# A change to a kernel

A Trainium2 kernel in Tile. Each change is traced through the code before it is run; then its result is given, and at the end why.

## The inputs

From the reference program:

~~~python
D_MODEL = 1024
BATCH = 1
SEQ = 1024
DEPTH = 1
CHUNK = 64
Q_BLOCK = 128
SB_HEADS = 8
SB_HEAD_DIM = 64
SB_WIDTH = SB_HEADS * SB_HEAD_DIM
DA_HEADS = 4
DA_HEAD_DIM = 64
DA_V_DIM = 2 * DA_HEAD_DIM
DA_QK_WIDTH = DA_HEADS * 2 * DA_HEAD_DIM
DA_V_WIDTH = DA_HEADS * DA_V_DIM
D_FF = 2816
N_SUB = 3
EPS = 1e-6
NEG = -1e30
IN_SIZES = (SB_WIDTH, SB_WIDTH, SB_WIDTH, DA_QK_WIDTH, DA_QK_WIDTH, DA_V_WIDTH, D_MODEL, D_MODEL)
IN_WIDTH = sum(IN_SIZES)
IN_SPLITS = tuple(int(v) for v in np.cumsum(IN_SIZES)[:-1])
kernel_name = "hybrid_stickbreak_diffattn_macaron_block"
_drawn_inputs = setup_inputs
def setup_inputs(seed: int = 0) -> dict:
    key = jax.random.key(seed)
    ks = jax.random.split(key, 24)
    f32 = jnp.float32
    def dense(k, shape, fan_in):
        return jax.random.normal(k, shape, f32) * fan_in ** -0.5
    L, D, F = DEPTH, D_MODEL, D_FF
    return {
        "x": jax.random.normal(ks[0], (BATCH, SEQ, D), f32),
        "c": jax.random.normal(ks[1], (BATCH, D), f32),
        "w_ada": dense(ks[2], (L, D, N_SUB * 3 * D), D),
        "b_ada": 0.01 * jax.random.normal(ks[3], (L, N_SUB * 3 * D), f32),
        "norm_pre": 1.0 + 0.05 * jax.random.normal(ks[4], (L, N_SUB, D), f32),
        "norm_post": 1.0 + 0.05 * jax.random.normal(ks[5], (L, N_SUB, D), f32),
        "ffn1_w_gate": dense(ks[6], (L, D, F), D),
        "ffn1_w_up": dense(ks[7], (L, D, F), D),
        "ffn1_w_down": dense(ks[8], (L, F, D), F),
        "w_in": dense(ks[9], (L, D, IN_WIDTH), D),
        "da_lambda_q1": 0.1 * jax.random.normal(ks[10], (L, DA_HEAD_DIM), f32),
        "da_lambda_k1": 0.1 * jax.random.normal(ks[11], (L, DA_HEAD_DIM), f32),
        "da_lambda_q2": 0.1 * jax.random.normal(ks[12], (L, DA_HEAD_DIM), f32),
        "da_lambda_k2": 0.1 * jax.random.normal(ks[13], (L, DA_HEAD_DIM), f32),
        "da_subln": 1.0 + 0.05 * jax.random.normal(ks[14], (L, DA_V_DIM), f32),
        "w_branch_sb": dense(ks[15], (L, SB_WIDTH, D), SB_WIDTH),
        "w_branch_da": dense(ks[16], (L, DA_V_WIDTH, D), DA_V_WIDTH),
        "w_out": dense(ks[17], (L, D, D), D),
        "ffn2_w_gate": dense(ks[18], (L, D, F), D),
        "ffn2_w_up": dense(ks[19], (L, D, F), D),
        "ffn2_w_down": dense(ks[20], (L, F, D), F),
    }
def setup_inputs(seed=0):
    import zlib
    import numpy as np
    out = dict(_drawn_inputs(seed))
    spreads = {}
    factors = {'b_ada': 3.752,
     'da_lambda_q1': 198.08,
     'da_subln': 3.326,
     'da_lambda_q2': 40.2,
     'da_lambda_k2': 8.0}
    for name, (base, spread) in spreads.items():
        noise = np.random.default_rng([zlib.crc32(name.encode()), seed]).standard_normal(out[name].shape)
        drawn = base * np.exp(spread * noise) if base else spread * noise
        out[name] = __import__('jax').numpy.asarray(drawn.astype(out[name].dtype))
    for name, factor in factors.items():
        out[name] = (out[name] * factor).astype(out[name].dtype)
    return out
~~~

## The kernel

This version passes the check below. Parts that the changes do not touch are left out, as marked.

~~~python
import math
from contextlib import ExitStack
import numpy as np
import concourse.bacc as bacc
import concourse.bass as bass
import concourse.tile as tile
from concourse import mybir
from concourse.bass_utils import run_bass_kernel_spmd
from concourse.masks import make_identity
F32 = mybir.dt.float32
F32R = mybir.dt.float32r
BF16 = mybir.dt.bfloat16
AF = mybir.ActivationFunctionType
ALU = mybir.AluOpType
PSUM = bass.MemoryType.PSUM
DRAM = bass.MemoryType.DRAM
P = 128
D = 1024
S = 1024
NK = D // P
NT = S // P
HALF = 512
DFF = 2816
NFF = DFF // P
EPS = 1e-6
NEG = -1e30
DA_HEADS = 4
HD = 64
LAMBDA_INIT = 0.8 - 0.6 * math.exp(-0.3 * 0)
NPAIR = NFF // 2
ROWS = 4
QT = 13
NFIRST = 3
STEPS = ((6, 8, 10), (0, 3, 6, 9), (1, 3, 5, 7), (2, 6, 9), (2, 5, 8), (4, 6, 8))
STG = 6
SB = 6
EXP_LN_TABLE = 6
SCALE = 1.0 / math.sqrt(HD)
def build(ctx, tc, A, out):
    nc = tc.nc
    V, ACT, PE, POOL, SP = nc.vector, nc.scalar, nc.tensor, nc.gpsimd, nc.sync
    const = ctx.enter_context(tc.tile_pool(name="const", bufs=1))
    dram = ctx.enter_context(tc.tile_pool(name="dram", bufs=1, space=DRAM))
    upool = ctx.enter_context(tc.tile_pool(name="upool", bufs=1))
    wpool = ctx.enter_context(tc.tile_pool(name="wpool", bufs=1))
    extra = {}
    mpool = ctx.enter_context(tc.tile_pool(name="mpool", bufs=1))
    ident = const.tile([P, P], F32, name="ident")
    make_identity(nc, ident)
    ones = const.tile([P, P], F32, name="ones")
    V.memset(ones, 1.0)
    colsT = const.tile([P, 128], F32, name="colsT")
    badaT, npreT, npostT = colsT[:, :72], colsT[:, 72:96], colsT[:, 96:120]
    few = const.tile([P, 24], F32, name="few")
    eps, lnb, warm = (few[:, n:n + 1] for n in range(3))
    V.memset(eps, EPS)
    V.memset(lnb, -32.0 * math.log(2.0))
    const.tile([P, 24], F32, name="spare")
    h_dram = [dram.tile([NT, P, D], F32, name=f"h_dram{i}") for i in range(2)]
    def bank_bufs(tag):
        return {"bufs": 6} if tag == "pa" else {}
    c_dram = dram.tile([1, D], F32, name="c_dram")
    def mod_sum(w, c, col, add, scale=1.0):
        return V.tensor_tensor_reduce(out=w, in0=w, in1=c, scale=scale, scalar=add, op0=ALU.mult, op1=ALU.add, accum_out=col)
    def mod_col(mp, j, c, add, scale=None, t=None):
        if t is None:
            t = const.tile([P, NK], F32, name=f"modcol{j}")
        for k in range(NK):
            w = mp.tile([P, D], F32, name="wada", tag="row", bufs=ROWS - 1)
            SP.dma_start(w, A["wada"][j * NK + k])
            mod_sum(w, c, t[:, k:k + 1], add[:, k:k + 1], 1.0 if scale is None else scale[:, k:k + 1])
            yield
        return t
    def pre_cols(i):
        return badaT[:, (3 * i + 1) * NK:(3 * i + 2) * NK], npreT[:, i * NK:(i + 1) * NK]
    def post_cols(i):
        return badaT[:, (3 * i + 2) * NK:(3 * i + 3) * NK], npostT[:, i * NK:(i + 1) * NK]
    def prepare_pre(i):
        add, scale = pre_cols(i)
        return V.scalar_tensor_tensor(add, add, 1.0, scale, ALU.add, ALU.mult)
    def prepare_cols():
        for i in range(3):
            if i > 0:
                prepare_pre(i)
            add, scale = post_cols(i)
            V.tensor_scalar_mul(scale, scale, 1.0 if i == 1 else 0.5)
            V.tensor_mul(add, add, scale)
    def silu_c(mp):
        c = mp.tile([P, D], F32, name="csil", tag="csil")
        SP.dma_start(c, c_dram.broadcast_to([P, D]))
        return c
    def mods(mp, i, c):
        b = yield from mod_col(mp, 3 * i, c, badaT[:, 3 * i * NK:(3 * i + 1) * NK])
        a = yield from mod_col(mp, 3 * i + 1, c, *pre_cols(i))
        ab[i] = a, b
    def mod_gate(mp, i, c):
        wide = mp.tile([P, 32], F32, name=f"gcol{i}", tag="gcol", bufs=1)
        V.memset(wide, 0.0)
        yield from mod_col(mp, 3 * i + 2, c, *post_cols(i), t=wide[:, :NK])
        turned = mp.tile([P, 32], F32, name=f"grow{i}", tag="growT", bufs=1)
        V.transpose(turned, wide)
        row = dram.tile([1, D], F32, name=f"g_dram{i}")
        for b in range(4):
            SP.dma_start(row.rearrange("o (k b c) -> b (o k) c", b=4, c=32)[b], turned[32 * b:32 * b + NK])
        gates[i] = row.broadcast_to([P, D])
    ab, gates = {}, {}
    after = []
    started = []
    made = []
    def split(src, pool=None, tag="ws", bufs=4, eng=V):
        raw = wpool.tile([P, D], F32, name="raw", tag="raw", bufs=2)
        SP.dma_start(raw, src)
        h = (pool or wpool).tile([P, D], F32R, name="wsH", tag=tag + "H", bufs=bufs)
        l = (pool or wpool).tile([P, D], F32R, name="wsL", tag=tag + "L", bufs=bufs)
        made[:] = ACT.copy(h, raw).ins, eng.tensor_sub(l, raw, h.bitcast(F32)).ins
        return h, l
    def rstd_of(src, parts=1):
        junk = mpool.tile([P, D + 64], BF16, name="junk", tag="junk", bufs=1)
        ss = mpool.tile([P, 2], F32, name="ss", tag="ss", bufs=4)
# ... lines 120 to 124 left out
        sq = mpool.tile([P, 1], F32, name="sq", tag="sq", bufs=4)
        ACT.activation(sq, ss[:, 0:1], AF.Sqrt, bias=eps)
        r = mpool.tile([P, 1], F32, name="rs", tag="rs", bufs=4)
        V.reciprocal(r, sq)
        return r
    def u_tile(c, k, half):
        pool = upool if half == 0 else extra["u1"]
        return pool.tile([P, HALF], F32R, name=f"u{c}{k}_{half}", tag=f"u{c}{k}_{half}")
    U, kept = {}, {}
    def pre_norm(src, eng=V):
        r = rstd_of(src)
        if eng is ACT:
            ACT.mul(src, src, r)
        else:
            eng.tensor_scalar_mul(src, src, r)
    def modulate(mp, ps, k, half, ab, mtag="u32", bufs=3, eng=V):
        a, b = ab
        u32 = mp.tile([P, HALF], F32, name="u32", tag=mtag, bufs=bufs)
        ACT.activation(u32, ps, AF.Identity, bias=b[:, k:k + 1], scale=a[:, k:k + 1])
        H, L = u_tile("H", k, half), u_tile("L", k, half)
        V.tensor_copy(H, u32)
        eng.tensor_sub(L, u32, H.bitcast(F32))
        U[k, half] = (H, L)
    def transposed(psum, hn, k, half, tag):
        ps = psum.tile([P, HALF], F32, name="tps", tag=tag, **bank_bufs(tag))
        for q in range(4):
            PE.transpose(ps[:, q * P:(q + 1) * P], hn[4 * half + q][:, k * P:(k + 1) * P], ident)
        return ps
    def transpose_half(mp, psum, hn, half, ab, ks=range(NK), tag="gu", **kw):
        for k in ks:
            modulate(mp, transposed(psum, hn, k, half, tag), k, half, ab, **kw)
            yield
    def mm3(ps, pairs):
        n = len(pairs)
        for i, ((aH, aL), (bH, bL)) in enumerate(pairs):
            PE.matmul(ps, aH, bH, start=i == 0, stop=False)
            PE.matmul(ps, aH, bL, start=False, stop=False)
            PE.matmul(ps, aL, bH, start=False, stop=i == n - 1)
    def wproj(ps, w, half):
        H, L = w
        mm3(ps, [((H[:, k * P:(k + 1) * P], L[:, k * P:(k + 1) * P]), U[k, half]) for k in range(NK)])
    def rstds(pool, srcs):
        n = len(srcs)
        ss = pool.tile([P, 4], F32, name="ss4", tag="ss4", bufs=2)
        for j, src in enumerate(srcs):
            junk = mpool.tile([P, D + 64], BF16, name="junk", tag="junk", bufs=1)
            ACT.activation(junk[:, :D], src, AF.Square, scale=1.0 / 32.0, accum_out=ss[:, j:j + 1])
            yield
        sq = pool.tile([P, 4], F32, name="sq4", tag="sq4", bufs=2)
        ACT.activation(sq[:, :n], ss[:, :n], AF.Sqrt, bias=eps)
        r = pool.tile([P, 4], F32, name="rs4", tag="rs4", bufs=2)
        V.reciprocal(r[:, :n], sq[:, :n])
        return r
    def post_norm_tile(y, g, res, dst, parts=1, tail=False):
        r = rstd_of(y, parts)
        cuts = [slice(0, HALF), slice(HALF, D)] if tail else [slice(0, D)]
        for c in cuts:
            V.scalar_tensor_tensor(y[:, c], y[:, c], r, g[:, c], ALU.mult, ALU.mult)
        for c in cuts:
            V.tensor_add(y[:, c], y[:, c], res[:, c])
            SP.dma_start(dst[:, c], y[:, c])
    def halves(pool, src, tag, bufs, w=HALF, eng=V):
        h = pool.tile([P, w], F32R, name=tag + "H", tag=tag + "H", bufs=bufs)
        l = pool.tile([P, w], F32R, name=tag + "L", tag=tag + "L", bufs=bufs)
        n = src.shape[1]
        h, l = h[:, :n], l[:, :n]
        ACT.copy(h, src)
        eng.tensor_sub(l, src, h.bitcast(F32))
        return h, l
    def take_first(hn, q):
        return V.tensor_sub(hn[q][:, :HALF], hn[4 + q][:, :HALF], hn[q][:, :HALF])
    def half1_blocks(pools, fp, psum, hn, abi, tag, taken=None):
        a, b = abi
        def operands(pool, names):
            for n in names:
                TB[n] = [[pool.tile([P, HALF], F32R, name=f"{n}{hl}", tag=f"{n}{hl}", bufs=4) for _ in range(4)] for hl in "HL"]
# ... lines 201 to 204 left out
        def tile(n):
            return fp.tile([P, HALF], F32, name=n, tag="q", bufs=QT)
        def put(n, j, t):
            h, l = TB[n]
            h, l = h[j], l[j]
            ACT.copy(h, t)
            V.tensor_sub(l, t, h.bitcast(F32))
        def block(n, k, half, scale, bias, tag):
            t = tile(n)
            ACT.activation(t, transposed(psum, hn, k, half, tag), AF.Identity, bias=bias, scale=scale)
            return t
        b22, t2, early = [], [], set()
        for j in range(4):
# ... lines 218 to 223 left out
            if j in kept:
                V.tensor_sub(t2[j], kept.pop(j), t2[j])
                early.add(j)
            yield
        yield
# ... lines 229 to 231 left out
        for j in range(4):
# ... lines 233 to 236 left out
            put("T4", j, t2[j])
# ... lines 238 to 243 left out
    TB = {}
    def first_half(n, j):
        return U[j, 0] if n == "B11" else U[j + 4, 0]
    def product(ps, w, bs, first, blocks=range(4)):
        H, L = w
        for k in blocks:
            ks = slice(k * P, (k + 1) * P)
            bH, bL = bs(k)
            PE.matmul(ps, H[:, ks], bH, start=first and k == 0, stop=False, skip_group_check=not first)
            PE.matmul(ps, H[:, ks], bL, start=False, stop=False, skip_group_check=not first)
            PE.matmul(ps, L[:, ks], bH, start=False, stop=k == 3, skip_group_check=not first)
    class Matrix:
        def __init__(self, fp, psum, src, gate):
            self.fp, self.psum, self.src, self.gate = fp, psum, src, gate
            self.c, self.w, self.parts = {}, None, None
        def load(self, raw=None, **kw):
            wH, wL = self.raw_halves(self.src[:, 0:2], raw, **kw)
            self.w = {"A11": (wH[:, :HALF], wL[:, :HALF]), "A12": (wH[:, HALF:], wL[:, HALF:])}
        def raw_halves(self, src, raw, **kw):
            if raw is None:
                raw = wpool.tile([P, 2, HALF], F32, name="raw", tag="raw", bufs=2)
                SP.dma_start(raw, src)
            self.r1 = raw
            return halves(wpool, raw.rearrange("p a b -> p (a b)"), "ws", 4, D, **kw)
        def sums(self, late, again, tag="s"):
            r1 = self.r1
            if again:
                pool, t = (wpool, "raw") if tag == "s" else (late, "r0")
                r1 = pool.tile([P, 2, HALF], F32, name="raw", tag=t, bufs=2)
                SP.dma_start(r1, self.src[:, 0:2])
            r2 = self.r2 = self.fp.tile([P, 2, HALF], F32, name="raw2", tag="raw2", bufs=2)
            SP.dma_start(r2, self.src[:, 2:4])
            s21 = late.tile([P, 2, HALF], F32, name="s21", tag=tag, bufs=4)
            self.s34 = s34 = late.tile([P, 2, HALF], F32, name="s34", tag=tag, bufs=4)
            V.tensor_add(s21[:, 1], r2[:, 0], r2[:, 1])
            V.tensor_sub(s21[:, 0], s21[:, 1], r1[:, 0])
            H = wpool.tile([P, D], F32R, name="wsH", tag="wsH", bufs=4)
            L = wpool.tile([P, D], F32R, name="wsL", tag="wsL", bufs=4)
# ... lines 282 to 290 left out
        def sums34(self):
            H, L = halves(wpool, self.s34.rearrange("p a b -> p (a b)"), "ws", 4, D)
            self.w["S3"], self.w["S4"] = (H[:, :HALF], L[:, :HALF]), (H[:, HALF:], L[:, HALF:])
        def last(self):
            self.w["A22"] = halves(wpool, self.r2[:, 1], "ws", 4, D)
        def q(self):
            return self.fp.tile([P, HALF], F32, name="q", tag="q", bufs=QT)
        def out(self, n, src):
            if self.gate is None:
                t = src if n != "C21" else self.q()
                ACT.activation(t, src, AF.Silu)
            else:
                t = self.gate.c[n]
                V.tensor_mul(t, src, t)
            self.c[n] = t
        def start_parts(self):
            self.bank = self.psum.tile([P, HALF], F32, name="bank", tag="pa", bufs=6)
            for k in range(4):
                product(self.bank, self.w["A11"], lambda k: first_half("B11", k), True, (k,))
                if k == 3 and not self.held:
                    self.copy11()
                yield
            tag, bufs = self.second
            b = self.psum.tile([P, HALF], F32, name="bank2", tag=tag, bufs=bufs)
            for k in range(4):
                product(b, self.w["A12"], lambda k: first_half("B21", k), True, (k,))
                if k < 3:
                    yield
            if self.c11 is None:
                self.copy11()
            V.tensor_add(self.c11, b, self.c11)
            self.out("C11", self.c11)
        def copy11(self):
            self.c11 = self.q()
            return ACT.copy(self.c11, self.bank)
        second, held, c11 = ("pb", 1), False, None
        def part(self, n=1):
            if self.parts is None:
                if self.w is None:
                    self.load()
                self.parts = self.start_parts()
            for _ in range(n):
                next(self.parts, None)
        def start(self):
            self.part(8)
        def p6(self):
            product(self.bank, self.w["S2"], block_of("T2"), False)
            self.c12 = self.q()
            ACT.copy(self.c12, self.bank)
        def p5(self):
            self.b = self.psum.tile([P, HALF], F32, name="bank2", tag="pb", bufs=1)
            product(self.b, self.w["S1"], block_of("T1"), True)
            self.c22 = self.q()
            self.copied = ACT.copy(self.c22, self.b)
        def p7(self):
            product(self.bank, self.w["S3"], block_of("T3"), False)
            self.added = V.tensor_add(self.c22, self.bank, self.c22)
            self.out("C22", self.c22)
        def p3(self):
            product(self.b, self.w["S4"], block_of("B22"), False)
            V.tensor_add(self.c12, self.b, self.c12)
            self.out("C12", self.c12)
        def p4(self):
            product(self.bank, self.w["A22"], block_of("T4"), False)
            self.out("C21", self.bank)
    def block_of(n):
        H, L = TB[n]
        return lambda k: (H[k], L[k])
    def rest(late, m, between=None):
        m.sums(late, False)
        m.sums34()
        m.last()
        if between is not None:
            between()
        m.p6()
        m.p5()
        m.p7()
        m.p3()
        m.p4()
    def rest_first(late, ms, done):
# ... lines 371 to 382 left out
        for i in range(2, len(ms)):
# ... lines 384 to 388 left out
            if nxt is not None:
                with tc.issue_after(m.copied.ins), tc.issue_after(m.added.ins):
                    nxt.sums(late, True)
            m.p3()
# ... lines 393 to 398 left out
    def hidden(late, c, hs, hd):
        a11, a12, a21, a22 = hs["C11"], hs["C21"], hs["C12"], hs["C22"]
        s21 = late.tile([P, 2, HALF], F32, name="s21", tag="s", bufs=4)
        s34 = late.tile([P, 2, HALF], F32, name="s34", tag="s", bufs=4)
# ... lines 403 to 406 left out
        for n, t in (("A11", a11), ("A12", a12), ("A22", a22)):
            hd[n, c] = dram.tile([P, HALF], F32, name=f"hd_{n}_{c}_{len(hd)}")
# ... lines 409 to 411 left out
    def store_queue(c):
        return POOL if c == NPAIR - 1 else SP
    def both(hd, n0, n1, c, t):
        d = dram.tile([P, 2, HALF], F32, name=f"d_{n0}_{c}")
        hd[n0, c], hd[n1, c] = d[:, 0], d[:, 1]
        store_queue(c).dma_start(d, t)
    def down_sums(fp, late, src, c, hd):
        r1 = wpool.tile([P, 2, HALF], F32, name="raw", tag="raw", bufs=2)
        SP.dma_start(r1, src[:, 0:2])
        r2 = fp.tile([P, 2, HALF], F32, name="raw2", tag="raw2", bufs=2)
        SP.dma_start(r2, src[:, 2:4])
        t21 = late.tile([P, 2, HALF], F32, name="t21", tag="s", bufs=4)
        t34 = late.tile([P, 2, HALF], F32, name="t34", tag="s", bufs=4)
# ... lines 425 to 430 left out
    def ffn(wg, wu, wd, start, pending, steps_fn, per_pair, steps2_fn, i, res_src, dst):
        hd = {}
        with tc.tile_pool(name="ffa", bufs=1, side="left", reuse_waits="tile") as fp, \
                tc.tile_pool(name="ffa_ps", bufs=1, space=PSUM, reuse_waits="tile") as psum:
            mats = {}
            def pair(c):
                g = Matrix(fp, psum, A[wg][c], None)
                mats[c] = g, Matrix(fp, psum, A[wu][c], g)
                return mats[c]
            first = [m for c in range(NFIRST) for m in pair(c)]
            start(fp, psum, first)
            with tc.tile_pool(name="fft", bufs=1, side="left", reuse_waits="tile") as tp, ExitStack() as more:
                pools = [tp]
                later = pending(pools, fp, psum, tag="y")
                for n, m in enumerate(first):
                    m.start()
                    if n:
                        next(later)
                with tc.tile_pool(name="ffs", bufs=1, side="left", reuse_waits="tile") as sp:
                    for m in first[:2]:
                        m.sums(sp, True, "s0")
                    for m in first[:2]:
                        m.sums34()
                pools.append(more.enter_context(tc.tile_pool(name="fft2", bufs=1, side="left", reuse_waits="tile")))
                next(later)
                for m in first[:2]:
                    m.p6()
                first[0].p5()
                for _ in later:
                    pass
                yp.close()
                with tc.tile_pool(name="late", bufs=1, side="right", reuse_waits="tile") as late:
                    steps = steps_fn(late)
                    def follow(n):
                        if n % 2 and n // 2 < NFIRST - 1:
                            hidden(late, n // 2, mats[n // 2][1].c, hd)
                        if n > 1:
                            if n % 2 == 0:
                                down_sums(fp, late, A[wd][n // 2 - 1], n // 2 - 1, hd)
                            for _ in range((per_pair(n // 2) + n % 2) // 2):
                                next(steps, None)
                    rest_first(late, first, follow)
                    for c in range(NFIRST, NPAIR):
                        for second, m in enumerate(pair(c)):
                            if second:
                                down_sums(fp, late, A[wd][c], c, hd)
                            m.start()
                            def between(m=m, c=c):
                                with tc.issue_after(m.summed.ins):
                                    hidden(late, c - 1, mats[c - 1][1].c, hd)
                                    if c == NFIRST + 1:
                                        down_sums(fp, late, A[wd][NFIRST - 1], NFIRST - 1, hd)
                            rest(late, m, None if second else between)
                        for _ in range(per_pair(c)):
                            next(steps, None)
                    hidden(late, NPAIR - 1, mats[NPAIR - 1][1].c, hd)
                    for _ in steps:
                        pass
        open_y()
        with tc.tile_pool(name="ffb0", bufs=1, side="left", reuse_waits="tile") as np_, \
                tc.tile_pool(name="ffb", bufs=1, side="left", reuse_waits="tile") as fp, \
                tc.tile_pool(name="nrm", bufs=1, side="left", reuse_waits="tile") as nrm, \
                tc.tile_pool(name="ffb_ps", bufs=4, space=PSUM, reuse_waits="tile") as psum:
            grow = np_.tile([P, D], F32, name="grow", tag="grow")
# ... lines 495 to 499 left out
            B = {"B11": 0, "B21": 2, "B22": 3}
            loads = []
            after[:] = [loads]
            def raw(n, c, cols=slice(0, HALF)):
                t = fp.tile([P, HALF], F32, name="stg", tag="stg", bufs=STG)[:, cols]
                loads.append(SP.dma_start(t, (A[wd][c][:, B[n]] if n in B else hd[n, c])[:, cols]))
                return t
            def mm(ps, s, t, ts, first, last, check, part=(0, 1, 2)):
                (sH, sL), (tH, tL) = s, t
                for n, (a, b) in enumerate(((sH, tH), (sH, tL), (sL, tH))):
                    if n in part:
                        PE.matmul(ps, a[:, ts], b, start=first and n == 0, stop=last and n == 2, skip_group_check=not check)
            copies = []
            y = [y_tile(t) for t in range(NT)]
            d0, d1 = slice(0, HALF), slice(HALF, D)
            banks = {}
            def finish(t):
                res = np_.tile([P, D], F32, name="res", tag="res", bufs=res_bufs)
                SP.dma_start(res, res_src(t))
                tail = i == 2 and t >= NT - 2
                post_norm_tile(y[t], grow, res, dst(t), 2 if tail else 1, tail)
                if i + 1 in ab:
                    pre_norm(y[t])
            def finish_all(ts):
                res, late = {}, []
                def load_res(t):
                    res[t] = np_.tile([P, D], F32, name="res", tag="res", bufs=res_bufs)
                    SP.dma_start(res[t], res_src(t))
                def moved():
                    with tc.issue_after(loads[-1].ins):
                        while late:
                            late.pop(0)()
# ... lines 532 to 553 left out
            for p, (sn, tn, bk) in enumerate((("A11", "B11", "A"), ("A12", "B21", "B"), ("S2", "T2", "A"), ("S1", "T1", "B"),
                                              ("S4", "B22", "B"), ("S3", "T3", "A"), ("A22", "T4", "A"))):
                if p in (0, 1, 3):
                    banks[bk] = [psum.tile([P, HALF], F32, name="bank" + bk, tag="p" + bk) for _ in range(4)]
# ... lines 558 to 574 left out
                        def block(c, s, t, ms=range(4), **kw):
                            for m in ms:
                                mm(bank[m], s, t, slice(m * P, (m + 1) * P), fresh and c == 0, c == NPAIR - 1, fresh, **kw)
# ... lines 578 to 651 left out
    def open_y():
        ypool[:] = [yp.enter_context(tc.tile_pool(name="ypool", bufs=1, side="right", reuse_waits="tile"))]
    def y_tile(t):
        return ypool[0].tile([P, D], F32, name=f"y{t}", tag=f"y{t}")
    open_y()
    xt = []
    def load_x(t):
        xt.append(y_tile(t))
        SP.dma_start(xt[t], A["x"][t * P:(t + 1) * P, :])
    def start0(fp, psum, mats):
        with tc.tile_pool(name="ff0", bufs=1, side="left", reuse_waits="tile") as sp:
            start0_(sp, fp, psum, mats)
    def start0_(sp, fp, psum, mats):
        ccol = sp.tile([P, NK], F32, name="ccol", tag="ccol")
# ... lines 666 to 669 left out
        SP.dma_start(colsT, A["colsT"])
        with tc.issue_after(silu.ins):
            ACT.activation(warm, eps, AF.Sqrt)
        queued = {}
        def queue(engine, f, *args, **kw):
            with tc.issue_after(queued[engine]) if engine in queued else ExitStack():
                i = f(*args, **kw)
            queued[engine] = i.ins
            return i
        def on_v(f, *args, **kw):
            return queue("V", f, *args, **kw)
        def on_a(f, *args, **kw):
            return queue("A", f, *args, **kw)
        c = sp.tile([P, D], F32, name="csil", tag="csil")
        spread = []
        for h in range(2):
            ps = psum.tile([P, HALF], F32, name="cps", tag="pa", bufs=6)
# ... lines 687 to 689 left out
        acol = const.tile([P, NK], F32, name="acol0")
        bcol = const.tile([P, NK], F32, name="bcol0")
        ab[0] = acol, bcol
        rows, raws = {}, {}
        def load_row(j):
            rows[j] = sp.tile([P, D], F32, name="w0", tag="row", bufs=10)
            SP.dma_start(rows[j], A["wada"][j])
        def load_raw(i):
            raws[i] = sp.tile([P, 2, HALF], F32, name="raw0", tag="raw0", bufs=4)
            SP.dma_start(raws[i], mats[i].src[:, 0:2])
        for k in range(5):
            if k == 4:
# ... lines 702 to 706 left out
        def shift(k):
            return on_v(mod_sum, rows[k], c, bcol[:, k:k + 1], badaT[:, k:k + 1])
        def scale(k):
            add, mul = pre_cols(0)
            return on_v(mod_sum, rows[NK + k], c, acol[:, k:k + 1], add[:, k:k + 1], mul[:, k:k + 1])
        ss = sp.tile([P, NT], F32, name="ss8", tag="ss8")
        sq = sp.tile([P, NT], F32, name="sq8", tag="sq8")
        rs = sp.tile([P, NT], F32, name="rs8", tag="rs8")
        def square(t):
            junk = mpool.tile([P, D + 64], BF16, name="junk", tag="junk", bufs=1)
            on_a(ACT.activation, junk[:, :D], xt[t], AF.Square, scale=1.0 / 32.0, accum_out=ss[:, t:t + 1])
        def root(t0, t1):
            on_a(ACT.activation, sq[:, t0:t1], ss[:, t0:t1], AF.Sqrt, bias=eps)
        def inverse(t0, t1):
            on_v(V.reciprocal, rs[:, t0:t1], sq[:, t0:t1])
        def normed(t, engine):
            if engine is ACT:
                on_a(ACT.mul, xt[t], xt[t], rs[:, t:t + 1])
            else:
                on_v(V.tensor_scalar_mul, xt[t], xt[t], rs[:, t:t + 1])
        def weights(m, raw):
            H, L = (wpool.tile([P, D], F32R, name="ws" + n, tag="ws" + n, bufs=4) for n in "HL")
            m.r1 = raw
            m.w = {n: (H[:, i * HALF:(i + 1) * HALF], L[:, i * HALF:(i + 1) * HALF]) for i, n in enumerate(("A11", "A12"))}
            flat = raw.rearrange("p a b -> p (a b)")
            on_a(ACT.copy, H, flat)
            return lambda: on_v(V.tensor_sub, L, flat, H.bitcast(F32))
        for m in mats[1:3]:
            m.second = "pa", 6
        for m in mats[:4]:
            m.held = True
        for t in range(4):
            square(t)
# ... lines 740 to 747 left out
            else:
                normed(t, ACT)
        low = weights(mats[0], raws[0])
        shift(0)
        scale(0)
        ps = transposed(psum, xt, 0, 0, "y")
        for k in range(NK):
            pool, tag, bufs = (sp, "u32", 3) if k < 4 else (fp, "q", QT)
            u32 = pool.tile([P, HALF], F32, name="u32", tag=tag, bufs=bufs)
            on_a(ACT.activation, u32, ps, AF.Identity, bias=bcol[:, k:k + 1], scale=acol[:, k:k + 1])
            if k + 1 < NK:
                ps = transposed(psum, xt, k + 1, 0, "y")
            H, L = u_tile("H", k, 0), u_tile("L", k, 0)
            on_a(ACT.copy, H, u32)
            if k in (2, 3, 4):
                square(k + 2)
            if k == 6:
                root(4, 7)
            for m in {5: mats[:2], 6: mats[2:3]}.get(k, ()):
                on_a(m.copy11)
            if k == 7:
                inverse(4, 7)
# ... lines 770 to 782 left out
            if k < 2:
                low = weights(mats[k + 1], raws[k + 1])
            U[k, 0] = H, L
            if k >= 4:
# ... lines 787 to 794 left out
            if k == 3:
                load_raw(3)
            for i, m in enumerate(mats[:3]):
                if k < 4 and i <= k:
                    m.part(k + 1 if i == k else 1)
# ... lines 800 to 802 left out
        normed(7, V)
        low = weights(mats[3], raws[3])
        for q in (1, 2, 3, 0):
            on_v(take_first, xt, q)
        low()
        mats[3].part(4)
        started.append(queued["V"])
        SP.dma_start(c_dram, c[0:1, :])
    def start_half(fp, psum, mats):
        pass
    def pending0(pools, fp, psum, tag):
        return half1_blocks(pools, fp, psum, xt, ab[0], tag, xt)
    def steps1(mp):
        with tc.issue_after(started[0]):
            prepare_cols()
        c = silu_c(mp)
        yield from mod_gate(mp, 0, c)
        yield from mods(mp, 1, c)
        yield from mod_gate(mp, 1, c)
    def steps1b(mp):
        yield from mods(mp, 2, silu_c(mp))
    def steps2(mp):
        yield from mod_gate(mp, 2, silu_c(mp))
    def no_steps(mp):
        yield
# ... lines 828 to 832 left out
def mixer(e):
# ... lines 834 to 837 left out
    tc, nc, A, wpool, dram, U = n.tc, n.nc, n.A, n.wpool, n.dram, n.U
    V, ACT, PE, POOL, SP = nc.vector, nc.scalar, nc.tensor, nc.gpsimd, nc.sync
    split, mm3, wproj, ident = n.split, n.mm3, n.wproj, n.ident
    g_d = dram.tile([2, NK, P, S], F32, name="g_d")
    y_d = dram.tile([2, 2, 2, P, 2, HALF], F32, name="y_d")
    stack0, stack = ExitStack(), ExitStack()
    n.extra["u1"] = stack0.enter_context(tc.tile_pool(name="u1", bufs=1, side="left", reuse_waits="tile"))
    with tc.tile_pool(name="mixa", bufs=1, side="left", reuse_waits="tile") as pa, \
            tc.tile_pool(name="mix_ps", bufs=2, space=PSUM, reuse_waits="tile") as psum, stack:
        lo, hi = slice(0, HD), slice(HD, P)
        class Job:
            def __init__(self, srcs):
                self.srcs = srcs
                self.order = (0, 1)
                self.w = None
                self.it = None
            def load(self):
                if self.w is None:
                    self.w = [split(s) for s in self.srcs]
            def step(self):
                if self.it is None:
                    self.load()
                    self.it = self.run()
                return next(self.it, self) is not self
            def product(self, ps, pairs):
                n = len(pairs)
                for i, ((aH, aL), (bH, bL)) in enumerate(pairs):
                    PE.matmul(ps, aH, bH, start=i == 0, stop=False)
                    yield
                    PE.matmul(ps, aH, bL, start=False, stop=False)
                    yield
                    PE.matmul(ps, aL, bH, start=False, stop=i == n - 1)
                    if i < n - 1:
                        yield
            def columns(self, half):
                ps = psum.tile([P, HALF], F32, name="pps", tag="gu")
                H, L = self.w[0]
                yield from self.product(ps, [((H[:, k * P:(k + 1) * P], L[:, k * P:(k + 1) * P]), U[k, half]) for k in range(NK)])
                return ps
            def run(self):
                for half in self.order:
                    yield from self.half(half)
                    yield
        class QJob(Job):
            def __init__(self, block, scale):
                super().__init__([A["win"][block]])
                self.scale = scale
            def half(self, half):
                if half == 0:
                    self.out = pa.tile([P, 2, S], F32R, name="q", tag="q", bufs=2)
                q = self.out
                sl = slice(half * HALF, (half + 1) * HALF)
                ps = yield from self.columns(half)
                for i, (rh, rl) in enumerate(((lo, hi), (hi, lo))):
                    ACT.mul(q[rh, i, sl], ps[rh], self.scale)
                    V.scalar_tensor_tensor(q[rl, i, sl], ps[rh], self.scale, q[rh, i, sl].bitcast(F32), ALU.mult, ALU.subtract)
        class KJob(Job):
            def __init__(self, block):
                super().__init__([A["win"][block]])
            def half(self, half):
                if half == 0:
                    self.out = (pa.tile([P, 2, S], F32R, name="kd", tag="kd", bufs=2),
                                pa.tile([P, 2, S], F32R, name="kl", tag="kl", bufs=2))
                kd, kl = self.out
                sl = slice(half * HALF, (half + 1) * HALF)
                ps = yield from self.columns(half)
                for i, (rh, rl) in enumerate(((lo, hi), (hi, lo))):
                    ACT.copy(kd[rh, i, sl], ps[rh])
                    V.tensor_sub(kl[rh, i, sl], ps[rh], kd[rh, i, sl].bitcast(F32))
                    POOL.tensor_copy(kd[rl, i, sl], kd[rh, i, sl])
                    POOL.tensor_copy(kl[rl, i, sl], kl[rh, i, sl])
        class GateJob(Job):
            def __init__(self, gi, c):
                super().__init__([A["win"][24 + gi * 8 + c]])
                self.dst = g_d[gi, c]
            def half(self, half):
                ps = yield from self.columns(half)
                gt = pa.tile([P, HALF], F32, name="gt", tag="gt", bufs=2)
                ACT.copy(gt, ps)
                SP.dma_start(self.dst[:, half * HALF:(half + 1) * HALF], gt)
        class VJob(Job):
            def __init__(self, branch, c):
                super().__init__([A["wv"][branch, c, kh] for kh in range(2)])
                self.sb = branch == 0
            def half(self, half):
                if half == 0:
                    self.out = pa.tile([P, NT, 4, 2, HD] if self.sb else [P, NT, 2, 256], F32R, name="v", tag="v")
                v = self.out
                for t in range(4 * half, 4 * half + 4):
                    ts = slice((t % 4) * P, (t % 4 + 1) * P)
                    ps = psum.tile([P, HALF], F32, name="vps", tag="z", bufs=3)[:, :256]
# ... lines 929 to 936 left out
                    H, L = (v[:, t, :, 0], v[:, t, :, 1]) if self.sb else (v[:, t, 0], v[:, t, 1])
# ... lines 938 to 947 left out
        def advance(n):
            if n > 0 and keep[0]:
                with tc.issue_after(last_pe[0].ins):
                    advance_(n)
            else:
                advance_(n)
        def advance_(n):
            for _ in range(n):
                while jobs:
                    for j in jobs[:2]:
                        j.load()
                    if jobs[0].step():
                        done[0] += 1
                        break
                    jobs.pop(0)
        def qk(q, k, i, qb, c0, c1):
            z = psum.tile([P, HALF], F32, name="z", tag="z", bufs=3)[:, :c1 - c0]
            qs = slice(qb * P, (qb + 1) * P)
            kd, kl = k
            PE.matmul(z, q[:, i, qs], kd[:, i, c0:c1], start=True, stop=False)
            last_pe[0] = PE.matmul(z, q[:, i, qs], kl[:, i, c0:c1], start=False, stop=True)
            return z
        def pieces(qb):
            L = (qb + 1) * P
            return L, [(c0, min(c0 + HALF, L)) for c0 in range(0, L, HALF)]
        hook = [None]
        def av(w0, w1, j, fill):
            def transpose(g):
                ps = psum.tile([P, 2, 256], F32, name="trp", tag="tr", bufs=2)
# ... lines 977 to 982 left out
                tH = mp.tile([P, 2, 256], F32R, name="tH", tag="tH", bufs=3)
                tL = mp.tile([P, 2, 256], F32R, name="tL", tag="tL", bufs=3)
# ... lines 985 to 988 left out
            def group(low, g, t):
                for i in range(2):
                    kb = 2 * g + i
                    half = kb == 2 * j + 1
                    qs = slice(P, 256) if half else slice(0, 256)
                    mms(low, kb, t[:, i, :P] if half else t[:, i], qs, kb == 2 * j and not low, kb == 1 and low == 1)
            def hooked():
                if hook[0] is not None:
                    hook[0]()
                    hook[0] = None
# ... lines 999 to 1014 left out
        def run_av(it, mms):
            try:
                it.send(mms)
            except StopIteration:
                pass
        def y_dst(branch, k, rows, j):
            return y_d[branch, j // 2, k // 2, rows, k % 2, (j % 2) * 256:(j % 2 + 1) * 256]
        def sb_weights(hp, par, j, q, k, fill):
            ws = []
            for qb in (2 * j, 2 * j + 1):
                L, cuts = pieces(qb)
                be = mp.tile([P, S], F32, name="be", tag="wa", bufs=4)
                f = mp.tile([P, S], F32, name="f", tag="wb", bufs=2)
# ... lines 1028 to 1043 left out
        def sb_out(hp, par, j, it, vt, fill):
            h = 2 * hp + par
            pav = psum.tile([P, HALF], F32, name="pav", tag="av", bufs=1)
            def mms(low, kb, w, qs, first, last):
                PE.matmul(pav[:, qs], vt[:, kb, h % 4].rearrange("p a d -> p (a d)"), w, start=first, stop=last)
            run_av(it, mms)
            y = mp.tile([P, 256], F32, name="ysb", tag="y32", bufs=2)
            ACT.copy(y[:HD], pav[hi, :256])
            V.tensor_add(y[:HD], pav[lo, :256], y[:HD])
            SP.dma_start(y_dst(0, hp, (lo, hi)[par], j), y[:HD])
        def da_weights(h, j, q, k, fill):
            slope = 2.0 ** (-8.0 * (h + 1) / DA_HEADS)
            ws = []
            for qb in (2 * j, 2 * j + 1):
                L, cuts = pieces(qb)
                es, rs = [], []
                for m in range(2):
                    ex = mp.tile([P, S], F32, name="ex", tag="wa" if m == 0 else "wb", bufs=4 if m == 0 else 2)
                    mx = mp.tile([P, 2], F32, name="mx", tag="mx", bufs=4)
# ... lines 1063 to 1067 left out
                    nm = mp.tile([P, 1], F32, name="nm", tag="nm", bufs=4)
# ... lines 1069 to 1071 left out
                    sm = mp.tile([P, 1], F32, name="sm", tag="sm", bufs=4)
                    ACT.activation(ex[:, :L], ex[:, :L], AF.Exp, bias=nm, scale=slope, accum_out=sm)
                    r = mp.tile([P, 1], F32, name="r", tag="r", bufs=4)
# ... lines 1075 to 1077 left out
                r2 = mp.tile([P, 1], F32, name="r2", tag="r2", bufs=4)
# ... lines 1079 to 1083 left out
        def da_out(h, j, it, vt, fill):
            pav = psum.tile([P, HALF], F32, name="pav", tag="av", bufs=1)
            o = pav[:, :256]
            def mms(low, kb, w, qs, first, last):
                cs = slice((h % 2) * P, (h % 2 + 1) * P)
                last_pe[0] = PE.matmul(o[:, qs], vt[:, kb, 0, cs], w, start=first, stop=last)
                if not low:
                    PE.matmul(o[:, qs], vt[:, kb, 1, cs], w, start=False, stop=False)
            run_av(it, mms)
            ms = mp.tile([P, 280], F32, name="ms", tag="ms", bufs=1)[:, :256]
            y = mp.tile([P, 256], F32, name="yda", tag="y32", bufs=2)
# ... lines 1095 to 1097 left out
            pn = psum.tile([P, HALF], F32, name="pn", tag="z", bufs=3)[:, :256]
            PE.matmul(pn, n.ones, ms, start=True, stop=True)
            V.tensor_scalar(ms, pn, 1.0 / P, EPS, ALU.mult, ALU.add)
            ln = mp.tile([P, 256], F32, name="ln", tag="ln", bufs=1)
# ... lines 1102 to 1109 left out
        def qk_jobs(u):
            if u < 4:
                return QJob(u, SCALE), KJob(4 + u)
            h = u - 4
            slope = 2.0 ** (-8.0 * (h + 1) / DA_HEADS)
            return QJob(12 + h, SCALE / slope), KJob(16 + h)
        cur = qk_jobs(0)
        vjob = VJob(0, 0)
        first = [cur[0], cur[1], vjob]
# ... lines 1119 to 1130 left out
        mp = stack.enter_context(tc.tile_pool(name="mixb", bufs=1, side="right", reuse_waits="tile"))
        identb = mp.tile([P, P], BF16, name="identb")
        V.tensor_copy(identb, ident)
        mask_sb = mp.tile([P, P], BF16, name="mask_sb")
        SP.dma_start(mask_sb, A["mask_sb"])
        dist = mp.tile([P, S], F32, name="dist")
        SP.dma_start(dist, A["dist"])
        subT = mp.tile([P, 16], F32, name="subT")[:, :1]
        SP.dma_start(subT, A["subT"])
        subs = mp.tile([P, 1], F32, name="subs")
        V.tensor_scalar_mul(subs, subT, 1.0 - LAMBDA_INIT)
        lam = mp.tile([P, 1], F32, name="lam")
        e2 = []
        for i in range(2):
            lq = mp.tile([P, HD], F32, name=f"lq{i}", tag="lq", bufs=2)
            SP.dma_start(lq, A[f"lq{i + 1}"].broadcast_to([P, HD]))
            lk = mp.tile([P, HD], F32, name=f"lk{i}", tag="lk", bufs=2)
            SP.dma_start(lk, A[f"lk{i + 1}"].broadcast_to([P, HD]))
            V.tensor_mul(lq, lq, lk)
            d = mp.tile([P, 1], F32, name=f"ld{i}")
            V.reduce_sum(d, lq, axis=mybir.AxisListType.X)
            ex = mp.tile([P, 1], F32, name=f"le{i}")
# ... lines 1153 to 1162 left out
        for u in range(8):
# ... lines 1164 to 1184 left out
            def fill(n):
                seen[0] += n * wt[si]
                advance(max(0, min(total, int(total * seen[0] / points)) - done[0]))
            q, k = cur[0].out, cur[1].out
            if u == 7:
                y0 = [pa.tile([P, 2, 2, HALF], F32, name="y0", tag=t, bufs=2) for t in ("q", "kd")]
# ... lines 1191 to 1234 left out
        def y_halves(src, br, kp):
            row = []
            for i in range(2):
                H, L = n.u_tile("H", br * 4 + kp * 2 + i, 1), n.u_tile("L", br * 4 + kp * 2 + i, 1)
                ACT.copy(H, src[:, i])
                V.tensor_sub(L, src[:, i], H.bitcast(F32))
                row.append((H, L))
            return row
        ys0 = [[x for kp in range(2) for x in y_halves(y0[br][:, kp], br, kp)] for br in range(2)]
    n.open_y()
    with stack0, tc.tile_pool(name="mrg", bufs=1, side="left", reuse_waits="tile") as mp, \
            tc.tile_pool(name="mrg_ps", bufs=4, space=PSUM, reuse_waits="tile") as psum:
        hn = []
        grow = mp.tile([P, D], F32, name="grow1", tag="grow")
        SP.dma_start(grow, n.gates[1])
        for half in range(2):
# ... lines 1251 to 1256 left out
            with behind:
                for br in range(2 * half):
                    row = []
                    for kp in range(2):
                        raw = mp.tile([P, 2, HALF], F32, name="yraw", tag="yraw", bufs=2)
# ... lines 1262 to 1265 left out
            for c2 in range(NK // 2):
                wb = [split(A[w][c2]) for w in ("wbs", "wbd")]
                for ci in range(2):
                    c = 2 * c2 + ci
                    parts = []
                    for br in range(2):
                        wH, wL = wb[br]
                        gt = mp.tile([P, HALF], F32, name="gt2", tag="gt2", bufs=4)
# ... lines 1274 to 1276 left out
                        ps = psum.tile([P, HALF], F32, name="bps", tag="gu")
# ... lines 1278 to 1282 left out
                    mH = mp.tile([P, HALF], F32R, name="mH", tag=f"mH{c}")
                    mL = mp.tile([P, HALF], F32R, name="mL", tag=f"mL{c}")
# ... lines 1285 to 1288 left out
            for q in range(2):
# ... lines 1290 to 1295 left out
                for t in range(4):
                    ts = slice(t * P, (t + 1) * P)
                    ps = psum.tile([P, HALF], F32, name="ops", tag="y")
# ... lines 1299 to 1302 left out
                    if q == 1:
                        tt = 4 * half + t
                        res = mp.tile([P, D], F32, name="res2", tag="res2", bufs=2)
# ... lines 1306 to 1320 left out
    def cols(w, n):
        k, m = w.shape
        return f(w.reshape(k // P, P, m // n, n).transpose(2, 1, 0, 3).reshape(m // n, P, (k // P) * n))
# ... lines 1324 to 1346 left out
def kernel(**inputs):
# ... lines 1348 to 1350 left out
    A = {}
    for name, a in arrays.items():
        A[name] = nc.dram_tensor("in_" + name, a.shape, mybir.dt.from_np(a.dtype), kind="ExternalInput").ap()
    o = nc.dram_tensor("out_0", (S, D), F32, kind="ExternalOutput").ap()
# ... lines 1355 to 1360 left out
~~~

## The check

Each version is built for the chip and then run in the instruction-level simulator with its race detector on. The run must end, and the outputs must be finite and agree with the reference within bounds. A version can fail by a data race, a semaphore race, a deadlock, NaN or inf, wrong values, a read of memory that it has not written, or a refusal by the build. The simulator fills memory that was never written with NaN and refuses most reads of bytes that still belong to an earlier tile. Tile gives a tile its slot at its first write; tiles of one tag take their slots in the order in which the code first writes them, while other ready work may be reordered; a deadlock over slots is found when the kernel is built.

## Change 1, to the kernel above

~~~diff
--- before.py
+++ after.py
@@ -234,6 +234,8 @@
                 H21, L21 = (t.bitcast(F32) for t in U[j + 4, 0])
                 V.tensor_sub(t2[j], H21, t2[j])
                 V.tensor_add(t2[j], t2[j], L21)
+            if j == 0:
+                yield
             put("T4", j, t2[j])
         yield
         for j in range(4):
@@ -318,12 +320,16 @@
                     yield
             if self.c11 is None:
                 self.copy11()
+            if self.later == "add":
+                yield
             V.tensor_add(self.c11, b, self.c11)
+            if self.later == "out":
+                yield
             self.out("C11", self.c11)
         def copy11(self):
             self.c11 = self.q()
             return ACT.copy(self.c11, self.bank)
-        second, held, c11 = ("pb", 1), False, None
+        second, held, c11, later = ("pb", 1), False, None, None
         def part(self, n=1):
             if self.parts is None:
                 if self.w is None:
@@ -443,7 +449,8 @@
                 pools = [tp]
                 later = pending(pools, fp, psum, tag="y")
                 for n, m in enumerate(first):
-                    m.start()
+                    with tc.issue_after(started[0]) if m.later else ExitStack():
+                        m.start()
                     if n:
                         next(later)
                 with tc.tile_pool(name="ffs", bufs=1, side="left", reuse_waits="tile") as sp:
@@ -456,6 +463,8 @@
                 for m in first[:2]:
                     m.p6()
                 first[0].p5()
+                with tc.issue_after(first[0].copied.ins):
+                    next(later)
                 for _ in later:
                     pass
                 yp.close()
@@ -735,6 +744,8 @@
             m.second = "pa", 6
         for m in mats[:4]:
             m.held = True
+        for m, later in zip(mats, ("add", "out", "add")):
+            m.later = later
         for t in range(4):
             square(t)
             root(t, t + 1)
@@ -805,6 +816,7 @@
         for q in (1, 2, 3, 0):
             on_v(take_first, xt, q)
         low()
+        on_a(ACT.activation, warm, eps, AF.Silu)
         mats[3].part(4)
         started.append(queued["V"])
         SP.dma_start(c_dram, c[0:1, :])
~~~

### Trace

**Step 1. The hunks.**
- H1: `half1_blocks` yields at `j == 0`, before `put("T4", 0, t2[0])`. It touches the `t2` tiles and the T4 operand tiles.
- H2: `start_parts` gains a yield before the add ("add") or before `out` ("out"). It touches `bank2` (PSUM tag `pa` or `pb`) and `c11` (tag `q`).
- H3: class attribute `later = None`.
- H4: `m.start()` goes under `issue_after(started[0])` if `m.later`.
- H5: after `first[0].p5()`, one `next(later)` runs under `issue_after(first[0].copied.ins)`.
- H6: `mats[0..2].later = "add", "out", "add"`.
- H7: an extra Silu activation into `warm`.

**Step 2. Do the delayed parts still finish?** `start_parts` had 7 yields, so the eighth `next` ended it. With `later` there are 8 yields and the ninth ends it. In `start0_`, mats[0] gets 1+1+1+1 parts for k = 0..3, mats[1] gets 2+1+1 and mats[2] gets 3+1, four each. The parts for k >= 4 are in left-out lines. Whatever remains is drained by `m.start()`, which is `part(8)`, in the `for n, m in enumerate(first)` loop. mats[3] has four left and no `later`, so eight suffice. If the hidden lines bring each of the three to eight, mats[0] stops before its add.

**Step 3. Is `gate.c["C11"]` present when mats[1] multiplies?** mats[1] stops before `out`, and mats[0].start() at n = 0 sets `self.c["C11"]` before n = 1. mats[3] reads mats[2].c, which is set at n = 2 before n = 3. The order of the loop closes this.

**Step 4. PSUM.** `pa` has 6 bufs, `pb` 1 and `y` 1, making 8 banks. The `pa` set in `start0_` is at most the banks of mats 0..3 and `bank2` of mats 1 and 2, which is 6. mats[4] needs one more, but the adds of mats[1] and mats[2] precede it in the code and free two. `pb` is held by mats[0] until its add at n = 0, and its next user is mats[3] at n = 3. The add is queued behind `started[0]`, the V subtraction for mats[3]'s weights, which needs only `raws[3]` and its ACT copy. No cycle arises here.

**Step 5. `started[0]` and `warm`.** `started.append(queued["V"])` runs in `start0_`, before H4 reads it. For later ffn calls `m.later` is None and an empty `ExitStack` is used. `warm` is a column of `few`; ACT reads the initialised `eps` and writes a value nobody reads. Silu is an ACT function, and a preload only moves a table switch.

**Step 6. H1 and H5: generator position.** The first loop yields 4 times, then once more: five `next` calls for n = 1..5. The sixth call, after `fft2` opens, formerly ran all four T4 puts. It now stops before the first. Are T1 and T2 there for `p6` and `p5`? The hunk's context fills lines 234 to 236, so the loop writes T4 only. T2 and T1 must come from earlier lines, which the move leaves alone. T4 itself is read by `p4`, much later. The values look sound.

**Step 7. What do the late T4 puts hold?** `put` does `ACT.copy(h, t)` then `V.tensor_sub(l, t, ...)`, so `t2[j]` lives until then. `block` takes its tile from `tile(n)`, tag `q`, `bufs=QT`, with QT = 13. Count of `q` tiles alive when `p6` of the first two matrices is reached:
- C11 of the three pairs: the up matrix multiplies into `self.gate.c[n]`, so one tile per pair: 3.
- `t2[0..3]`: 4, none released now.
- `b22[0..3]`: 4, if they come from `block`; the appending lines are left out, but the list exists beside `t2`, and the second-phase lines are where T3 must still be made.

That is 11. Then `self.c12 = self.q()` for first[0] makes 12, for first[1] 13, and `self.c22 = self.q()` in first[0].p5() makes 14. The old order had released four `t2` tiles first: 3 + 4 + 3 = 10.

**Step 8. Can a slot come free for c22?** The write that takes the 14th slot is `self.copied = ACT.copy(self.c22, self.b)`. H5 puts the ACT instructions of the next generator piece behind exactly that instruction, and those are the four `ACT.copy(h, t)` of T4. So no `t2` tile is released before `copied` issues. Without H5's edge the puts, being ready, could move ahead; with it they cannot. The C11 tiles and first[0]'s c12 wait for `hidden`, first[1]'s c12 for `p3`, both later and needing T3, T4 or B22 work.

**Step 9. Can `b22` be released instead?** The last piece of the generator runs outside `issue_after`, so its ready ACT work may be reordered ahead. A B22 put alone could go early. T3 = B22 - B12 also has to be formed, and B12 is not among the stored first-half operands. `yp.close()` comes only after the generator is exhausted, which fits a tail that still transposes from the `y` tiles through `block`. Such a block needs a new `q` tile, and tiles of one tag are first written in code order, so it stands behind c22. Then `b22[j]` stays live for the subtraction. The loop is c22 waiting for a slot, T4 puts waiting for `copied`, the T3 block waiting behind c22. Lines 240 to 243 are left out. If T3 were made in place without a new tile, `b22` could free and the cycle would open.

**Step 10. Correction on scope.** The count in step 7 does not depend on H2 or H6: by n = 5 all six matrices are finished and mats[1].c11 has been released by its multiply. `kept` tiles are popped in the first loop and do not add. The second ffn call reaches the same 14.

**Step 11. Weighing.** The C11 delays, `pb` use and the Silu preload close. The one serious place is the NoSync edge onto `copied` with the `t2` tiles held: 14 `q` tiles against 13 slots, where releasing `t2` needs the instruction that lacks the slot. The forecast is a slot deadlock found at build, uncertain only as far as the hidden `b22` and T3 lines allow an earlier release.

Verdict before the run: it deadlocks (chance of passing: 36 in 100).

### Result

The version deadlocked.

~~~text
DeadlockException: Deadlock detected!
Tile raw_1063 (needed by I-1064, InstDMACopy from kernel.py::426) is waiting for a slot of tag 'raw' (without tag= or offset=, a tile's tag is its name) of pool 'wpool' (bufs=2); all of that tag's slots are held by raw_859, raw_997.
Tile q_754 (needed by I-755, InstTensorCopy from kernel.py::350) is waiting for a slot of tag 'q' (without tag= or offset=, a tile's tag is its name) of pool 'ffa' (bufs=13); all of that tag's slots are held by b22_474, b22_497, b22_535, b22_592, q_347, q_374, q_568, q_725, q_739, t2_481, t2_504, t2_542, t2_599.
Tile wsH_855 (needed by I-857, InstTensorCopy from kernel.py::191) is waiting for a slot of tag 'wsH' (without tag= or offset=, a tile's tag is its name) of pool 'wpool' (bufs=4); all of that tag's slots are held by wsH_669, wsH_677, wsH_681, wsH_808.
Tile tps_775 (needed by I-776, InstMatmult from kernel.py::151) is waiting for a slot of tag 'y' of pool 'ffa_ps' (bufs=1); all of that tag's slots are held by tps_765.
Tile bank2_840 (needed by I-841, InstMatmult from kernel.py::254) is waiting for a slot of tag 'pb' of pool 'ffa_ps' (bufs=1); all of that tag's slots are held by bank2_741.
Tile raw2_999 (needed by I-1000, InstDMACopy from kernel.py::277) is waiting for a slot of tag 'raw2' (without tag= or offset=, a tile's tag is its name) of pool 'ffa' (bufs=2); all of that tag's slots are held by raw2_663, raw2_861.
If the tiles on a line above must be live at the same time, raise bufs= for their tag or give some of them another tag.
  line 1367, in kernel: with tile.TileContext(nc) as tc:
~~~

## Trying a fix

Steps 7 and 8 found it: q_754 is first[0]'s c22 at line 350, and all 13 `q` slots are held, four by t2_481, t2_504, t2_542 and t2_599. Anchoring the T4 puts to first[1]'s c12 copy, q_739, delays them yet frees t2.

~~~diff
--- before.py
+++ after.py
@@ -343,5 +343,5 @@
             product(self.bank, self.w["S2"], block_of("T2"), False)
             self.c12 = self.q()
-            ACT.copy(self.c12, self.bank)
+            return ACT.copy(self.c12, self.bank)
         def p5(self):
             self.b = self.psum.tile([P, HALF], F32, name="bank2", tag="pb", bufs=1)
@@ -462,8 +462,8 @@
                 next(later)
                 for m in first[:2]:
-                    m.p6()
+                    moved = m.p6()
+                with tc.issue_after(moved.ins):
+                    next(later)
                 first[0].p5()
-                with tc.issue_after(first[0].copied.ins):
-                    next(later)
                 for _ in later:
                     pass
~~~

The c12 copies fill slots 12 and 13 without any T4 work, so the new edge can be met. The puts then release four t2 tiles, leaving nine `q` tiles, and c22 is the tenth. No tile or pool grows, and the order of first writes in `q` stays as it was. The risk left is a second wait in the left-out tail, or another fault from the delayed C11 parts, which the deadlock hid; neither looks likely. Chance of passing: 82 in 100.

The patched version passed the check.

The run confirms that the puts fit once they follow first[1]'s c12 copy; the patched version was not run on a chip. The patch cures the fault, for the check, and keeps the split of the generator. It gives up the order of `p5`'s copy before the T4 puts: c22 now needs one of their slots. Raising `QT` to 14 is another place, its space untested. The delayed C11 parts and the Silu preload were not tested alone.

## Why change 1 failed

A tile may not wait for a slot whose release is ordered behind that tile's own first write. The rule comes from the code (`bufs=QT`, `issue_after`) and the message. Before the change, the `next(later)` ahead of the `p6` calls traced all four T4 puts with no edge to a later copy, so the `t2` slots could come free before `first[0].p5()` asked for its own.

On a chip. The build stops while the instructions are being ordered, so no program exists and nothing reaches a chip.

The trace in hindsight. Steps 7 and 8 decided it, and the passing run agrees with them.

A side claim in step 4 is false. It says the subtraction for mats[3]'s weights "needs only `raws[3]` and its ACT copy". `on_v` chains it through `queued["V"]`, so it also issues after `normed(7, V)` and the four `take_first` calls. The conclusion drawn there survives, since the patched version keeps that chain.

Step 6 concludes "so the loop writes T4 only" without line 233, which is not printed. For T2 the passing run bears it out, since both `p6` calls still come before the rest of that loop. Step 7 guessed that `b22` uses tag `q`; the message confirms it. Step 9 guessed at the T3 block from left-out lines; that no `b22` was freed is now settled. Step 10's statement that the second call "reaches the same 14" rests on left-out lines and was not tested by itself.

To carry over. When a change places work behind an instruction with `issue_after`, count the live tiles of that instruction's output tag at its first write, and check that none of the releases it needs lies in the work placed behind it.
